# A change to a kernel

A Trainium2 kernel in Tile. Each change is traced through the code before it is run; then its result is given, and at the end why.

## The inputs

From the reference program:

~~~python
D_MODEL = 1024
BATCH = 1
SEQ = 512
DEPTH = 1
ATT_HEADS = 16
ATT_KV_HEADS = 2
ATT_HEAD_DIM = 64
WINDOW = 128
ATT_BLOCK = 128
SSD_EXPAND = 2
SSD_D_INNER = SSD_EXPAND * D_MODEL
SSD_HEAD_DIM = 64
SSD_HEADS = SSD_D_INNER // SSD_HEAD_DIM
SSD_GROUPS = 4
SSD_STATE = 128
SSD_CONV = 4
SSD_CHUNK = 128
FFN_HIDDEN = -(-8 * D_MODEL // (3 * 256)) * 256
LN_EPS = 1e-5
RMS_EPS = 1e-5
DEEPNORM_ALPHA = (2 * DEPTH) ** 0.25
DEEPNORM_BETA = (8 * DEPTH) ** -0.25
Q_DIM = ATT_HEADS * ATT_HEAD_DIM
KV_DIM = ATT_KV_HEADS * ATT_HEAD_DIM
BC_DIM = SSD_GROUPS * SSD_STATE
CONV_DIM = SSD_D_INNER + 2 * BC_DIM
IN_SIZES = (Q_DIM, KV_DIM, KV_DIM, SSD_D_INNER, SSD_D_INNER, BC_DIM, BC_DIM, SSD_HEADS, 2 * D_MODEL)
IN_DIM = sum(IN_SIZES)
kernel_name = 'hybrid_ssd_swa_sink_alibi_deepnorm'
~~~

The reference program's inputs, by name, type and shape:

~~~text
x: float32 [1, 512, 1024]
ln_in_g: float32 [1024]
ln_in_b: float32 [1024]
w_in: float32 [1, 1024, 8480]
conv_w: float32 [1, 4, 3072]
conv_b: float32 [1, 3072]
dt_bias: float32 [1, 32]
a_log: float32 [1, 32]
d_skip: float32 [1, 32]
ssd_norm_w: float32 [1, 2048]
att_sinks: float32 [1, 16]
w_ssd_out: float32 [1, 2048, 1024]
w_att_out: float32 [1, 1024, 1024]
w_mix_out: float32 [1, 1024, 1024]
ln_mix_g: float32 [1, 1024]
ln_mix_b: float32 [1, 1024]
w_ffn_gate: float32 [1, 1024, 2816]
w_ffn_up: float32 [1, 1024, 2816]
w_ffn_down: float32 [1, 2816, 1024]
ln_ffn_g: float32 [1, 1024]
ln_ffn_b: float32 [1, 1024]
~~~

## The kernel

This version passes the check below.

~~~python
from contextlib import ExitStack
import numpy as np
import concourse.bass as bass
import concourse.tile as tile
from concourse import mybir
from concourse.masks import make_identity
from concourse._compat import with_exitstack
F32 = mybir.dt.float32
F32R = mybir.dt.float32r
I32 = mybir.dt.int32
AF = mybir.ActivationFunctionType
ALU = mybir.AluOpType
AX = mybir.AxisListType
P = 128
S = 512
D = 1024
NT = S // P
KD = D // P
NQ = 8
NG = 4
NH = 32
NF = 22
EPS = 1e-5
ALPHA = 2.0 ** 0.25
BIG = 1e30
RAW = 4
F_ATT = (2.0, 2.0, 2.0, 4.0, 2.5)
F_SSD = ((6.0, 6.0, 6.0), (6.0, 6.0, 6.0), (6.0, 6.0, 6.0), (5.0, 5.0, 5.0))
F_END = (12.0, 3.0)
U_K, U_V, U_Q = 0, 1, 2
U_XBC = 10
U_Z = 34
U_GA = 50
U_GB = 58
U_YB = 66
U_YA = 74
U_MIX = 90
U_FG = 98
U_FU = 120
U_FD = 142
N_UNITS = 164
C_CW = 0
C_CB = 96
C_DS = 120
C_NW = 136
C_DTB = 152
C_LN = 153
N_COLS = 201
@with_exitstack
def kernel_body(
    ctx: ExitStack,
    tc: tile.TileContext,
    x: bass.AP,
    wall: bass.AP,
    wdt: bass.AP,
    pcol: bass.AP,
    a_log: bass.AP,
    sinks: bass.AP,
    ln_in: bass.AP,
    ln_mix: bass.AP,
    ln_ffn: bass.AP,
    out: bass.AP,
):
    nc = tc.nc
    ctx.enter_context(tc.manual_schedule(engines={mybir.EngineType.PE}))
    PSUM = bass.MemoryType.PSUM
    def pool(name, bufs=1, **kw):
        return tc.tile_pool(name=name, bufs=bufs, reuse_waits="tile", **kw)
    const = ctx.enter_context(pool("const"))
    wp = ctx.enter_context(pool("wp"))
    dram = ctx.enter_context(tc.tile_pool(name="dram", bufs=1, space=bass.MemoryType.DRAM))
    ident = const.tile([P, P], F32, name="ident")
    make_identity(nc, ident)
    tri = const.tile([P, P], F32, name="tri")
    nc.gpsimd.memset(tri, 1.0)
    nc.gpsimd.affine_select(
        out=tri, in_=tri, pattern=[[1, P]], compare_op=ALU.is_ge, fill=0.0,
        base=0, channel_multiplier=-1,
    )
    ones = const.tile([P, P], F32, name="ones")
    nc.gpsimd.memset(ones, 1.0)
    eps_t = const.tile([P, 1], F32, name="eps_t")
    nc.gpsimd.memset(eps_t, EPS)
    pc = const.tile([P, N_COLS], F32, name="pc")
    al_b = const.tile([P, NH], F32, name="al_b")
    snk = const.tile([P, 16], F32, name="snk")
    nsnk = const.tile([P, 16], F32, name="nsnk")
    class Units:
        def __init__(self, order, ahead, slots):
            self.order, self.ahead, self.slots = order, ahead, slots
            self.raws, self.split, self.nload, self.nsplit, self.pos = {}, {}, 0, 0, 0
        def load(self, upto):
            while self.nload < min(upto, len(self.order)):
                w = wp.tile([P, D], F32, name="w_raw", tag="w_raw", bufs=RAW)
                nc.sync.dma_start(out=w, in_=wall[self.order[self.nload]])
                self.raws[self.nload] = w
                self.nload += 1
        def prepare(self, upto, eng=None):
            while self.nsplit < min(upto, len(self.order)):
                self.load(self.nsplit + RAW)
                w = self.raws.pop(self.nsplit)
                pl, tag, bufs = self.slots(self.order[self.nsplit])
                hi = pl.tile([P, D], F32R, name="w_hi", tag=tag + "h", bufs=bufs)
                lo = pl.tile([P, D], F32R, name="w_lo", tag=tag + "l", bufs=bufs)
                nc.scalar.copy(out=hi, in_=w)
                (eng or nc.vector).tensor_sub(out=lo, in0=w, in1=hi.bitcast(F32))
                self.split[self.nsplit] = (hi, lo)
                self.nsplit += 1
        def next(self, unit, kt=KD, ahead=None):
            assert self.order[self.pos] == unit, (self.pos, self.order[self.pos], unit)
            self.prepare(self.pos + (self.ahead if ahead is None else ahead))
            hi, lo = self.split.pop(self.pos)
            self.pos += 1
            return tuple(a.rearrange("p (k n) -> p k n", k=kt) for a in (hi, lo))
    def mm3(ps, lhs, rhs, start, stop):
        (lh, ll), (rh, rl) = lhs, rhs
        nc.tensor.matmul(ps, lh, rh, start=start, stop=False)
        nc.tensor.matmul(ps, lh, rl, start=False, stop=False)
        nc.tensor.matmul(ps, ll, rh, start=False, stop=stop)
    class Filler:
        def __init__(self):
            self.q, self.done, self.owed = [], set(), 0.0
        def add(self, name, gen):
            self.q.append((name, gen))
        def step(self):
            while self.q:
                name, gen = self.q[0]
                try:
                    next(gen)
                    return True
                except StopIteration:
                    self.q.pop(0)
                    self.done.add(name)
            return False
        def fill(self, us):
            self.owed += us / 0.65
            while self.owed >= 1.0 and self.step():
                self.owed -= 1.0
            self.owed = min(self.owed, 1.0)
        def need(self, name):
            while name not in self.done:
                if not self.step():
                    assert name in self.done, name
                self.owed -= 1.0
    def ln_stats(pl, src):
        st = pl.tile([P, 2, 6], F32, name="ln_st", tag="ln_st", bufs=2)
        for i in range(2):
            nc.vector.bn_stats(out=st[:, i], in_=src[:, i * 512:(i + 1) * 512])
        mv = pl.tile([P, 2], F32, name="ln_mv", tag="ln_mv", bufs=3)
        nc.vector.bn_aggr(out=mv, in_=st)
        rs = pl.tile([P, 1], F32, name="ln_rs", tag="ln_rs", bufs=3)
        nc.scalar.activation(rs, mv[:, 1:2], AF.Sqrt, bias=eps_t, scale=1.0)
        return mv[:, 0:1], rs
    def normalize(src, mean, rs):
        nc.vector.tensor_scalar(
            out=src, in0=src, scalar1=mean, scalar2=rs, op0=ALU.subtract, op1=ALU.mult)
    def affine(src, dst, gb):
        nc.gpsimd.tensor_mul(dst, src, gb[:, 0])
        nc.gpsimd.tensor_add(dst, dst, gb[:, 1])
    def load_gb(gb, ap):
        nc.sync.dma_start(out=gb, in_=ap.unsqueeze(0).broadcast_to([P, 2, D]))
    def transposed_k(pp, f, srcs, k, ln, hi, lo, lo_eng):
        n = len(srcs) * P
        ps = pp.tile([P, n], F32, name="ps_tr", tag="ax")
        for i, t in enumerate(srcs):
            nc.tensor.transpose(ps[:, i * P:(i + 1) * P], t[:, k * P:(k + 1) * P], ident)
        g = pc[:, C_LN + 16 * ln + k:C_LN + 16 * ln + k + 1]
        b = pc[:, C_LN + 16 * ln + 8 + k:C_LN + 16 * ln + 8 + k + 1]
        nc.scalar.activation(hi, ps, AF.Identity, bias=b, scale=g)
        nc.vector.tensor_scalar(out=f, in0=ps, scalar1=g, scalar2=b, op0=ALU.mult, op1=ALU.add)
        lo_eng.tensor_sub(out=lo, in0=f, in1=hi.bitcast(F32))
    def split_to(hi, lo, src):
        nc.scalar.copy(out=hi, in_=src)
        nc.vector.tensor_sub(out=lo, in0=src, in1=hi.bitcast(F32))
    h_d = dram.tile([S, D], F32, name="h_d")
    a_d = dram.tile([P, P], F32, name="a_d")
    e_d = dram.tile([P, P], F32, name="e_d")
    def xbc(g):
        return [U_XBC + 16 + g, U_XBC + 20 + g] + [U_XBC + 4 * g + t for t in range(4)]
    x0 = xbc(0)
    order = [U_K, U_V, U_Q, U_Q + 1, U_Q + 2]
    for t in range(3, NQ):
        order += [x0.pop(0), U_Q + t]
    order += x0
    order += [U_GB + f for f in range(KD)]
    order += [U_YB + f for f in range(KD)]
    for g in range(NG):
        if g + 1 < NG:
            order += xbc(g + 1)
        order += [U_Z + 4 * g + t for t in range(4)]
        if g > 0:
            order += [U_YA + 4 * (g - 1) + i for i in range(4)]
    order += [U_GA, U_GA + 1, U_GA + 2, U_GA + 3, U_YA + 12, U_YA + 13,
              U_GA + 4, U_GA + 5, U_YA + 14, U_GA + 6, U_GA + 7, U_YA + 15]
    units = Units(order, 3, lambda u: (wp, "w_", 3))
    p1 = ctx.enter_context(ExitStack())
    ph1 = p1.enter_context(pool("ph1"))
    psA = p1.enter_context(tc.tile_pool(name="psA", bufs=3, space=PSUM))
    psX = p1.enter_context(tc.tile_pool(name="psX", bufs=5, space=PSUM))
    hT_hi = ph1.tile([P, KD, S], F32R, name="hT_hi")
    hT_lo = ph1.tile([P, KD, S], F32R, name="hT_lo")
    x_sb = ph1.tile([P, NT, D], F32, name="x_sb", tag="tB")
    filler = Filler()
    fill, need = filler.fill, filler.need
    def axt(shape, name):
        return psX.tile(shape, F32, name=name, tag="ax")
    def acc_tile(name):
        return psA.tile([P, S], F32, name=name, tag="mm")
    def product(unit, a_hi, a_lo, evac):
        ps = acc_tile("ps_mm")
        hi, lo = units.next(unit)
        for k in range(KD):
            mm3(ps, (hi[:, k], lo[:, k]), (a_hi[:, k], a_lo[:, k]), k == 0, k == KD - 1)
            if k == KD - 1:
                evac(ps)
            yield
    def cols(t):
        return t.rearrange("p (g j c t) -> p g j c t", g=NG, j=2, c=NT)
    dtv = const.tile([P, P], F32, name="dtv")
    dec = const.tile([P, P], F32, name="dec")
    cdec = const.tile([P, P], F32, name="cdec")
    nac = const.tile([P, P], F32, name="nac")
    def dt_chain(w, ps):
        dtr = w[0:NH, 0:S]
        xd, ee, ss, s2, pl, dA, acT, eT, ea = (w[:, (4 + i) * P:(5 + i) * P] for i in range(9))
        ea = ea[:, 0:NH]
        nc.scalar.activation(dtr, ps[0:NH], AF.Identity, bias=pc[0:NH, C_DTB:C_DTB + 1], scale=1.0)
        yield
        pst = axt([P, NT, NH], "ps_dtT")
        for c in range(NT):
            nc.tensor.transpose(pst[:, c], dtr[:, c * P:(c + 1) * P], ident[0:NH, 0:NH])
        xd5 = cols(xd)
        pst5 = pst.rearrange("p c (g t j) -> p g j c t", g=NG, t=4)
        for g in range(NG):
            nc.vector.tensor_copy(xd5[:, g], pst5[:, g])
        nc.vector.scalar_tensor_tensor(out=ee, in0=xd, scalar=-1.0, in1=xd, op0=ALU.mult, op1=ALU.min)
        nc.scalar.activation(ee, ee, AF.Exp)
        nc.vector.tensor_scalar_add(ss, ee, 2.0)
        nc.vector.reciprocal(ss, ss)
        nc.vector.tensor_mul(ss, ss, ee)
        nc.vector.tensor_mul(s2, ss, ss)
        nc.vector.tensor_scalar_mul(pl, s2, 1.0 / 17.0)
        for n in range(7, 0, -1):
            nc.vector.scalar_tensor_tensor(
                out=pl, in0=pl, scalar=1.0 / (2 * n + 1), in1=s2, op0=ALU.add, op1=ALU.mult)
        nc.vector.scalar_tensor_tensor(out=pl, in0=pl, scalar=1.0, in1=ss, op0=ALU.add, op1=ALU.mult)
        nc.vector.tensor_scalar_max(xd, xd, 0.0)
        nc.vector.scalar_tensor_tensor(out=dtv, in0=pl, scalar=2.0, in1=xd, op0=ALU.mult, op1=ALU.add)
        nc.scalar.activation(ea, al_b, AF.Exp)
        ea5 = ea.rearrange("p (g t j) -> p g j t", g=NG, t=4)
        dA5, dt5 = cols(dA), cols(dtv)
        for g in range(NG):
            for j in range(2):
                nc.vector.scalar_tensor_tensor(
                    out=dA5[:, g, j], in0=dt5[:, g, j], scalar=-1.0,
                    in1=ea5[:, g, j].unsqueeze(1).broadcast_to([P, NT, 4]), op0=ALU.mult, op1=ALU.mult)
        yield
        ps1 = axt([P, P], "ps_ac")
        nc.tensor.matmul(ps1, tri, dA, start=True, stop=True)
        ps2 = axt([P, P], "ps_tot")
        nc.tensor.matmul(ps2, ones, dA, start=True, stop=True)
        ps3 = axt([P, P], "ps_acT")
        nc.tensor.matmul(ps3, dA, tri, start=True, stop=True)
        nc.vector.tensor_scalar_mul(nac, ps1, -1.0)
        nc.scalar.activation(cdec, ps2, AF.Exp)
        nc.vector.tensor_add(dec, ps2, nac)
        nc.scalar.activation(dec, dec, AF.Exp)
        nc.vector.tensor_copy(acT, ps3)
        nc.scalar.activation(eT, ps3, AF.Exp)
        nc.gpsimd.dma_start(out=a_d, in_=acT)
        nc.gpsimd.dma_start(out=e_d, in_=eT)
        yield
    xbc_t = {}
    def g_xbc(g, i):
        if i < 2:
            unit_i = 16 + 4 * i + g
            dst = ph1.tile([P, S], F32, name="bc_f", tag="bc", bufs=4)
        else:
            unit_i = 4 * g + i - 2
            dst = ph1.tile([P, S], F32, name="xs_f", tag="xs", bufs=8)
        xbc_t[g, i] = dst
        def evac(ps):
            acc = ph1.tile([P, S], F32, name="cacc", tag="cacc", bufs=2)
            cw = C_CW + 4 * unit_i
            nc.scalar.activation(
                acc, ps, AF.Identity, bias=pc[:, C_CB + unit_i:C_CB + unit_i + 1], scale=pc[:, cw + 3:cw + 4])
            for d in range(1, 4):
                nc.vector.scalar_tensor_tensor(
                    out=acc[:, d:], in0=ps[:, :S - d], scalar=pc[:, cw + 3 - d:cw + 4 - d],
                    in1=acc[:, d:], op0=ALU.mult, op1=ALU.add)
            nc.scalar.activation(dst, acc, AF.Silu)
        yield from product(U_XBC + unit_i, hT_hi, hT_lo, evac)
    at_stack = ExitStack()
    at = at_stack.enter_context(pool("att", side="right"))
    ln_t = at.tile([P, 4, D], F32, name="ln_t", tag="attT_lo")
    wdt_sb = at.tile([P, KD, NH], F32, name="wdt_sb")
    wdt_hi = at.tile([P, KD, NH], F32R, name="wdt_hi")
    wdt_lo = at.tile([P, KD, NH], F32R, name="wdt_lo")
    kd = [at.tile([P, S], F32, name=f"kd{i}") for i in range(2)]
    vT = at.tile([P, S], F32, name="vT")
    v_sb = at.tile([P, NT, P], F32, name="v_sb")
    q_t = {}
    def evac_q(t, ps):
        q_t[t] = at.tile([P, S], F32, name="q_f", tag="q_f", bufs=3)
        nc.scalar.mul(out=q_t[t], in_=ps, mul=0.125)
    def g_q(t):
        yield from product(U_Q + t, hT_hi, hT_lo, lambda ps: evac_q(t, ps))
    def g_gb(f):
        yield from product(
            U_GB + f, hT_hi, hT_lo, lambda ps: nc.scalar.activation(tB[:, f], ps, AF.Sigmoid))
    def g_yb(f):
        yield from product(
            U_YB + f, attT_hi, attT_lo,
            lambda ps: nc.vector.tensor_tensor(out=tB[:, f], in0=tB[:, f], in1=ps, op=ALU.mult))
    def scores(t):
        kv, q = t // 4, q_t[t]
        bp = at.tile([P, 2, 2 * P], F32, name="bp", tag="bp", bufs=2)
        for j in range(2):
            nc.vector.tensor_scalar_mul(bp[:, j], relm, -(2.0 ** (-0.5 * (2 * t + j + 1))))
        sc = at.tile([P, 2, 7, P], F32, name="sc", tag="sc", bufs=2)
        for j in range(2):
            js = slice(64 * j, 64 * j + 64)
            for half in range(2):
                ps = axt([P, 2, 2 * P], "ps_sc")
                for i in range(2):
                    n = 2 * half + i
                    k0 = max(n - 1, 0) * P
                    k1 = (n + 1) * P
                    nc.tensor.matmul(
                        ps[:, i, 2 * P - (k1 - k0):], q[js, n * P:(n + 1) * P], kd[kv][js, k0:k1],
                        start=True, stop=True)
                if half == 0:
                    nc.vector.tensor_tensor(out=sc[:, j, 0], in0=ps[:, 0, P:], in1=bp[:, j, P:], op=ALU.add)
                    nc.vector.tensor_tensor(
                        out=sc[:, j, 1:3].rearrange("p b k -> p (b k)"),
                        in0=ps[:, 1], in1=bp[:, j], op=ALU.add)
                else:
                    nc.vector.tensor_tensor(
                        out=sc[:, j, 3:7].rearrange("p (n b) k -> p n (b k)", n=2),
                        in0=ps, in1=bp[:, j].unsqueeze(1).broadcast_to([P, 2, 2 * P]), op=ALU.add)
            if j == 0:
                yield
        nm = at.tile([P, 2, NT], F32, name="nm", tag="nm", bufs=2)
        nc.vector.tensor_reduce(out=nm[:, :, 0:1], in_=sc[:, :, 0:1], op=ALU.max, axis=AX.X, negate=True)
        for j in range(2):
            nc.vector.tensor_reduce(
                out=nm[:, j, 1:4], in_=sc[:, j, 1:7].rearrange("p (n b) k -> p n (b k)", n=3),
                op=ALU.max, axis=AX.X, negate=True)
        sk = slice(2 * t, 2 * t + 2)
        nc.vector.tensor_tensor(
            out=nm, in0=nm, in1=nsnk[:, sk].unsqueeze(2).broadcast_to([P, 2, NT]), op=ALU.min)
        es = at.tile([P, 2, NT], F32, name="es", tag="es", bufs=2)
        nc.vector.tensor_tensor(
            out=es, in0=nm, in1=snk[:, sk].unsqueeze(2).broadcast_to([P, 2, NT]), op=ALU.add)
        nc.scalar.activation(es, es, AF.Exp)
        sm = at.tile([P, 2, NT], F32, name="sm", tag="sm", bufs=2)
        for j in range(2):
            for n in range(NT):
                a = sc[:, j, max(2 * n - 1, 0):2 * n + 1]
                nc.scalar.activation(
                    a, a, AF.Exp, bias=nm[:, j, n:n + 1], scale=1.0, accum_out=sm[:, j, n:n + 1])
        nc.vector.tensor_add(sm, sm, es)
        nc.vector.reciprocal(sm, sm)
        for j in range(2):
            nc.vector.tensor_scalar_mul(sc[:, j, 0], sc[:, j, 0], sm[:, j, 0:1])
            a = sc[:, j, 1:7].rearrange("p (n b) k -> p n (b k)", n=3)
            nc.gpsimd.tensor_tensor(
                out=a, in0=a, in1=sm[:, j, 1:4].unsqueeze(2).broadcast_to([P, 3, 2 * P]), op=ALU.mult)
        att_p[t] = sc
        yield
    att_p = {}
    def weighted_values(t):
        kv, sc = t // 4, att_p.pop(t)
        pT = at.tile([P, 2, 7, P], F32, name="pT", tag="pT", bufs=1)
        for j in range(2):
            for b0, b1 in ((0, 4), (4, 7)):
                ps = axt([P, 4, P], "ps_pt")
                for b in range(b0, b1):
                    nc.tensor.transpose(ps[:, b - b0], sc[:, j, b], ident)
                if b0 == 0:
                    nc.scalar.copy(out=pT[:, j, b0:b1], in_=ps[:, 0:b1 - b0])
                else:
                    nc.vector.tensor_copy(pT[:, j, b0:b1], ps[:, 0:b1 - b0])
            yield
        ps = axt([P, S], "ps_o")
        for n in (0, 2, 1, 3):
            w = min(2, NT - n)
            for j in range(2):
                nc.tensor.matmul(
                    ps[64 * j:64 * j + 64, n * P:(n + w) * P], v_sb[:, n, kv * 64:kv * 64 + 64],
                    pT[:, j, 2 * n:2 * n + w].rearrange("p b k -> p (b k)"),
                    start=(n == 0), stop=(n == NT - 1))
        split_to(attT_hi[:, t], attT_lo[:, t], ps)
        yield
    x0 = [(0, i) for i in range(6)]
    filler.add("q1", g_q(1))
    filler.add("q2", g_q(2))
    for t in range(3, NQ):
        filler.add(("x",) + x0[0], g_xbc(*x0.pop(0)))
        filler.add(f"q{t}", g_q(t))
    filler.add("x0", g_xbc(*x0.pop(0)))
    for f in range(KD):
        filler.add("gb", g_gb(f))
    for ti in range(NT):
        nc.sync.dma_start(out=x_sb[:, ti], in_=x[ti * P:(ti + 1) * P])
    nc.sync.dma_start(out=wdt_sb, in_=wdt)
    nc.sync.dma_start(out=pc, in_=pcol)
    units.load(3)
    gb1 = ln_t[:, 0:2]
    load_gb(gb1, ln_in)
    w = [(wdt_hi, wdt_lo)]
    ps = [axt([P, S], "ps_dt")] + [acc_tile("ps_mm") for _ in range(3)]
    ps[0] = ps[0][0:NH]
    f_t = at.tile([P, 3, S], F32, name="f_t", tag="sc", bufs=2)
    x_t = [x_sb[:, ti] for ti in range(NT)]
    def hT_tile(k):
        transposed_k(psX, f_t[:, k % 3], x_t, k, 0, hT_hi[:, k], hT_lo[:, k], nc.vector)
    with tc.manual_schedule(engines={mybir.EngineType.DVE, mybir.EngineType.Activation}):
        st = {0: ln_stats(at, x_t[0])}
        for ti in range(NT):
            if ti + 1 < NT:
                st[ti + 1] = ln_stats(at, x_t[ti + 1])
            else:
                split_to(wdt_hi, wdt_lo, wdt_sb)
            mv, rs = st[ti]
            nc.vector.reciprocal(rs, rs)
            normalize(x_t[ti], mv, rs)
        units.prepare(1)
        hT_tile(0)
        units.prepare(2, nc.gpsimd)
        hT_tile(1)
        units.prepare(3)
        w += [units.next(u, ahead=0) for u in (U_K, U_V, U_Q)]
        for k in range(KD):
            for o in range(4):
                mm3(ps[o], [a[:, k] for a in w[o]], (hT_hi[:, k], hT_lo[:, k]), k == 0, k == KD - 1)
            if k + 2 < KD:
                hT_tile(k + 2)
    for ti in range(NT):
        ht = ln_t[:, 2 + ti % 2]
        affine(x_sb[:, ti], ht, gb1)
        nc.gpsimd.dma_start(out=h_d[ti * P:(ti + 1) * P], in_=ht)
    rel_i = at.tile([P, 2 * P], I32, name="rel_i")
    nc.gpsimd.iota(rel_i, pattern=[[-1, 2 * P]], base=P, channel_multiplier=1)
    relm = at.tile([P, 2 * P], F32, name="relm")
    nc.vector.tensor_copy(relm, rel_i)
    nc.gpsimd.affine_select(
        out=relm, in_=relm, pattern=[[-1, 2 * P]], compare_op=ALU.is_ge, fill=BIG,
        base=P, channel_multiplier=1,
    )
    nc.gpsimd.affine_select(
        out=relm, in_=relm, pattern=[[1, 2 * P]], compare_op=ALU.is_ge, fill=BIG,
        base=-1, channel_multiplier=-1,
    )
    nc.sync.dma_start(out=al_b, in_=a_log.unsqueeze(0).broadcast_to([P, NH]))
    nc.sync.dma_start(out=snk, in_=sinks.unsqueeze(0).broadcast_to([P, 16]))
    nc.vector.tensor_scalar_mul(nsnk, snk, -1.0)
    dtc = dt_chain(at.tile([P, 14 * P], F32, name="dt_w", tag="pT"), ps[0])
    next(dtc)
    nc.scalar.copy(out=kd[0][0:64], in_=ps[1][0:64])
    nc.scalar.copy(out=kd[1][64:128], in_=ps[1][64:128])
    nc.gpsimd.dma_start(out=kd[0][64:128], in_=kd[0][0:64])
    nc.gpsimd.dma_start(out=kd[1][0:64], in_=kd[1][64:128])
    evac_q(0, ps[3])
    nc.scalar.copy(out=vT, in_=ps[2])
    fill(2.6)
    next(dtc)
    psv = axt([P, NT, P], "ps_vt")
    for c in range(NT):
        nc.tensor.transpose(psv[:, c], vT[:, c * P:(c + 1) * P], ident)
    nc.vector.tensor_copy(v_sb, psv)
    fill(4.0)
    s0 = scores(0)
    next(s0)
    fill(2.0)
    next(s0)
    fill(3.0)
    tB = ph1.tile([P, KD, S], F32, name="tB", tag="tB")
    attT_hi = at.tile([P, NQ, S], F32R, name="attT_hi")
    attT_lo = at.tile([P, NQ, S], F32R, name="attT_lo", tag="attT_lo")
    for t in range(NQ):
        if t + 1 < NQ:
            need(f"q{t + 1}")
            s1 = scores(t + 1)
            next(s1)
            fill(F_ATT[0])
            next(s1)
        else:
            s1 = None
            fill(F_ATT[0])
        fill(F_ATT[1])
        if t == 0:
            next(dtc)
        wv = weighted_values(t)
        next(wv)
        fill(F_ATT[2])
        next(wv)
        fill(F_ATT[3])
        next(wv)
        fill(F_ATT[4])
    for f in range(KD):
        filler.add("yb", g_yb(f))
    need("gb")
    while "yb" not in filler.done or any(n == "yb" for n, _ in filler.q):
        filler.step()
    at_stack.close()
    ya_stack = p1.enter_context(ExitStack())
    l2 = ya_stack.enter_context(pool("l2"))
    yacc = l2.tile([P, KD, S], F32, name="yacc")
    ssd_stack = ExitStack()
    sd = ssd_stack.enter_context(pool("ssd", side="right"))
    ar = a_d.rearrange("(g j c t) l -> g c j (t l)", g=NG, j=2, c=NT)
    er = e_d.rearrange("(g j c t) l -> g c j (t l)", g=NG, j=2, c=NT)
    dt5, dec5, cd5, nac5 = cols(dtv), cols(dec), cols(cdec), cols(nac)
    z_t, y_t, yn_t, L_t, E_t, a_t, h_t = {}, {}, {}, {}, {}, {}, {}
    def ssd_pre(i):
        g, c = divmod(i, NT)
        L = sd.tile([P, 2, 4, P], F32, name="L", tag="L", bufs=3)
        L_t[i] = L
        nc.sync.dma_start(
            out=L.rearrange("p j t l -> p j (t l)"),
            in_=ar[g, c].unsqueeze(0).broadcast_to([P, 2, 4 * P]))
        if c > 0:
            E = sd.tile([P, 4, P], F32, name="E", tag="E", bufs=2)
            E_t[i] = E
            for j in range(2):
                nc.sync.dma_start(
                    out=E[64 * j:64 * j + 64].rearrange("p t l -> p (t l)"),
                    in_=er[g, c, j].unsqueeze(0).broadcast_to([64, 4 * P]))
        for j in range(2):
            nc.gpsimd.tensor_tensor(
                out=L[:, j], in0=L[:, j], in1=nac5[:, g, j, c].unsqueeze(2).broadcast_to([P, 4, P]), op=ALU.add)
        Lf = L.rearrange("p j t l -> p (j t) l")
        nc.gpsimd.affine_select(
            out=Lf, in_=Lf, pattern=[[0, 8], [1, P]], compare_op=ALU.is_ge, fill=-BIG,
            base=0, channel_multiplier=-1)
        nc.scalar.activation(L, L, AF.Exp)
    def ssd_a(i):
        g, c = divmod(i, NT)
        cs = slice(c * P, (c + 1) * P)
        b_f, c_f = xbc_t[g, 0], xbc_t[g, 1]
        xs = [xbc_t[g, 2 + t] for t in range(4)]
        if c == 0:
            y = sd.tile([P, 4, S], F32, name="y_g", tag="y_g", bufs=1)
            y_t[g] = y
            for t in range(4):
                nc.scalar.mul(out=y[:, t], in_=xs[t], mul=pc[:, C_DS + 4 * g + t:C_DS + 4 * g + t + 1])
        L = L_t[i]
        ps = axt([P, P], "ps_cb")
        nc.tensor.matmul(ps, b_f[:, cs], c_f[:, cs], start=True, stop=True)
        cb = sd.tile([P, P], F32, name="cb", tag="cb", bufs=2)
        nc.scalar.copy(out=cb, in_=ps)
        Lf = L.rearrange("p j t l -> p (j t) l")
        nc.vector.tensor_tensor(out=Lf, in0=Lf, in1=cb.unsqueeze(1).broadcast_to([P, 8, P]), op=ALU.mult)
        ps = axt([P, 4, 2, 64], "ps_x")
        for t in range(4):
            nc.tensor.transpose(ps[:, t].rearrange("p j d -> p (j d)"), xs[t][:, cs], ident)
        X = sd.tile([P, 4, 2, 64], F32, name="X", tag="X", bufs=2)
        for j in range(2):
            nc.vector.tensor_tensor(
                out=X[:, :, j], in0=ps[:, :, j],
                in1=dt5[:, g, j, c].unsqueeze(2).broadcast_to([P, 4, 64]), op=ALU.mult)
        bt = Xd = None
        if c < NT - 1:
            ps = axt([P, P], "ps_bt")
            nc.tensor.transpose(ps, b_f[:, cs], ident)
            bt = sd.tile([P, P], F32, name="bt", tag="bt", bufs=2)
            nc.scalar.copy(out=bt, in_=ps)
            Xd = sd.tile([P, 4, 2, 64], F32, name="Xd", tag="Xd", bufs=2)
            for j in range(2):
                nc.gpsimd.tensor_tensor(
                    out=Xd[:, :, j], in0=X[:, :, j],
                    in1=dec5[:, g, j, c].unsqueeze(2).broadcast_to([P, 4, 64]), op=ALU.mult)
        a_t[i] = (X, bt, Xd)
    def ssd_b(i):
        g, c = divmod(i, NT)
        cs = slice(c * P, (c + 1) * P)
        y, c_f, L = y_t[g], xbc_t[g, 1], L_t.pop(i)
        X, bt, Xd = a_t.pop(i)
        h_prev = h_t.pop(g, None)
        if c < NT - 1:
            pss = axt([P, 4, 2, 64], "ps_st")
            nc.tensor.matmul(
                pss.rearrange("p t j d -> p (t j d)"), bt, Xd.rearrange("p t j d -> p (t j d)"),
                start=True, stop=True)
            h = sd.tile([P, 4, 2, 64], F32, name="h_st", tag="h_st", bufs=2)
            h_t[g] = h
            if c == 0:
                nc.scalar.copy(out=h, in_=pss)
            else:
                for j in range(2):
                    nc.gpsimd.tensor_tensor(
                        out=h[:, :, j], in0=h_prev[:, :, j],
                        in1=cd5[:, g, j, c].unsqueeze(2).broadcast_to([P, 4, 64]), op=ALU.mult)
                nc.vector.tensor_add(h, h, pss)
        if c > 0:
            pso = axt([P, 4, P], "ps_yo")
            for t in range(4):
                nc.tensor.matmul(
                    pso[:, t], h_prev[:, t].rearrange("p j d -> p (j d)"), c_f[:, cs], start=True, stop=True)
            yo = sd.tile([P, 4, P], F32, name="yo", tag="tmp", bufs=3)
            nc.vector.tensor_mul(yo, pso, E_t.pop(i))
            nc.gpsimd.tensor_add(y[:, :, cs], y[:, :, cs], yo)
        yield
        psd = axt([P, 4, P], "ps_yd")
        for t in range(4):
            for j in range(2):
                nc.tensor.matmul(
                    psd[64 * j:64 * j + 64, t], X[:, t, j], L[:, j, t], start=True, stop=True)
        nc.vector.tensor_add(y[:, :, cs], y[:, :, cs], psd)
        yield
    def g_z(g, t):
        def evac(ps):
            z = sd.tile([P, S], F32, name="z", tag="z", bufs=4)
            nc.scalar.activation(z, ps, AF.Silu)
            z_t[g, t] = z
        yield from product(U_Z + 4 * g + t, hT_hi, hT_lo, evac)
    def gate_norm(g):
        y = y_t[g]
        sq = sd.tile([P, S], F32, name="sq", tag="sq")
        for t in range(4):
            nc.vector.tensor_mul(y[:, t], y[:, t], z_t.pop((g, t)))
            if t == 0:
                nc.scalar.square(out=sq, in_=y[:, t])
            else:
                s1 = sd.tile([P, S], F32, name="s1", tag="tmp", bufs=3)
                nc.scalar.square(out=s1, in_=y[:, t])
                nc.gpsimd.tensor_add(sq, sq, s1)
        yield
        ps = axt([P, NT], "ps_ms")
        for c in range(NT):
            nc.tensor.matmul(ps[:, c:c + 1], sq[:, c * P:(c + 1) * P], ones[:, 0:1], start=True, stop=True)
        r = sd.tile([P, NT], F32, name="r", tag="r", bufs=2)
        nc.scalar.activation(r, ps, AF.Sqrt, bias=eps_t, scale=1.0 / 512.0)
        nc.vector.reciprocal(r, r)
        yield
        psb = axt([P, S], "ps_rb")
        for c in range(NT):
            nc.tensor.matmul(
                psb[:, c * P:(c + 1) * P], r[:, c:c + 1].broadcast_to([P, P]), ident, start=True, stop=True)
        yh = l2.tile([P, 4, S], F32R, name="yh", tag="yh", bufs=1)
        yl = l2.tile([P, 4, S], F32R, name="yl", tag="yl", bufs=1)
        for t in range(4):
            i = 4 * g + t
            nc.vector.scalar_tensor_tensor(
                out=y[:, t], in0=y[:, t], scalar=pc[:, C_NW + i:C_NW + i + 1], in1=psb,
                op0=ALU.mult, op1=ALU.mult)
            split_to(yh[:, t], yl[:, t], y[:, t])
        yn_t[g] = (yh, yl)
        yield
    def g_ya(g, i, evac):
        ps = [acc_tile("ps_mm"), acc_tile("ps_mm")]
        hi, lo = units.next(U_YA + 4 * g + i, 4)
        yh, yl = yn_t[g]
        for u in range(2):
            us = slice(u * P, (u + 1) * P)
            for k in range(4):
                mm3(ps[u], (hi[:, k, us], lo[:, k, us]), (yh[:, k], yl[:, k]), k == 0, k == 3)
                if k == 3:
                    evac(2 * i + u, ps[u])
                yield
    def evac_ya(g):
        def evac(f, ps):
            if g == 0:
                nc.scalar.copy(out=yacc[:, f], in_=ps)
            else:
                nc.vector.tensor_add(yacc[:, f], yacc[:, f], ps)
        return evac
    sga = {}
    def g_ga(f):
        def evac(ps):
            sga[f] = ph1.tile([P, S], F32, name="sga", tag="xs", bufs=8)
            nc.scalar.activation(sga[f], ps, AF.Sigmoid)
            nc.gpsimd.tensor_mul(yacc[:, f], yacc[:, f], sga[f])
            nc.gpsimd.tensor_add(yacc[:, f], yacc[:, f], tB[:, f])
        yield from product(U_GA + f, hT_hi, hT_lo, evac)
    def add_stage(g):
        if g + 1 < NG:
            for i in range(6):
                filler.add(f"x{g + 1}", g_xbc(g + 1, i))
        for t in range(4):
            filler.add(f"z{g}{t}", g_z(g, t))
        if g > 0:
            for i in range(4):
                filler.add(f"ya{g - 1}{i}", g_ya(g - 1, i, evac_ya(g - 1)))
        if g == NG - 1:
            for f in range(4):
                filler.add(f"ga{f}", g_ga(f))
    def all_done(prefix):
        while any(str(n).startswith(prefix) for n, _ in filler.q):
            filler.step()
    ssd_pre(0)
    ssd_pre(1)
    ssd_a(0)
    fill(4.0)
    norm = iter(())
    for i in range(NG * NT):
        g, c = divmod(i, NT)
        if c == 0 and g > 0:
            norm = gate_norm(g - 1)
            next(norm)
        if c == 0:
            add_stage(g)
        f0, f1, f2 = F_SSD[g]
        if i + 2 < NG * NT:
            ssd_pre(i + 2)
        if i + 1 < NG * NT:
            if c == NT - 1:
                all_done(f"x{g + 1}")
            ssd_a(i + 1)
        fill(f0)
        b = ssd_b(i)
        next(b)
        fill(f1)
        next(norm, None)
        next(b)
        fill(f2)
        next(norm, None)
        if c == NT - 1:
            all_done(f"z{g}")
            if g > 0:
                all_done(f"ya{g - 1}")
    norm = gate_norm(NG - 1)
    next(norm)
    fill(F_END[0])
    next(norm)
    fill(F_END[1])
    next(norm)
    ssd_stack.close()
    r3s = ExitStack()
    r3 = r3s.enter_context(pool("r3", side="right"))
    mT_hi = r3.tile([P, KD, S], F32R, name="mT_hi")
    mT_lo = r3.tile([P, KD, S], F32R, name="mT_lo")
    def evac_mix(f, ps):
        s = sga.pop(f)
        nc.vector.tensor_mul(s, s, ps)
        nc.vector.tensor_add(s, s, yacc[:, f])
        split_to(mT_hi[:, f], mT_lo[:, f], s)
    all_done("ga")
    filler.add("e", g_ya(3, 0, evac_mix))
    filler.add("e", g_ya(3, 1, evac_mix))
    filler.add("e", g_ga(4))
    filler.add("e", g_ga(5))
    filler.add("e", g_ya(3, 2, evac_mix))
    filler.add("e", g_ga(6))
    filler.add("e", g_ga(7))
    filler.add("e", g_ya(3, 3, evac_mix))
    all_done("e")
    p1.close()
    order = [U_MIX + k for k in range(KD)] * 2
    order += [U_FG, U_FU, U_FG + 1, U_FU + 1]
    for f in range(2, NF):
        order += [U_FG + f, U_FU + f, U_FD + f - 2]
    order += [U_FD + NF - 2, U_FD, U_FD + NF - 1] + [U_FD + f for f in range(1, NF)]
    ph2 = ctx.enter_context(pool("ph2"))
    units = Units(
        order, 3, lambda u: (ph2, "wf_", 4) if U_FG <= u < U_FD else (wp, "w_", 3))
    h2 = ph2.tile([P, NT, D], F32, name="h2")
    h2T_hi = ph2.tile([P, KD, S], F32R, name="h2T_hi")
    h2T_lo = ph2.tile([P, KD, S], F32R, name="h2T_lo")
    psn = ctx.enter_context(ExitStack())
    psX = psn.enter_context(tc.tile_pool(name="psN", bufs=2, space=PSUM, side="right"))
    psm = ctx.enter_context(ExitStack())
    ps0 = psm.enter_context(tc.tile_pool(name="psM0", bufs=2, space=PSUM))
    ps1 = psm.enter_context(tc.tile_pool(name="psM1", bufs=4, space=PSUM))
    gb2 = ph2.tile([P, 2, D], F32, name="gb2", tag="ln_gb")
    load_gb(gb2, ln_mix)
    res = []
    for ti in range(NT):
        hr = r3.tile([P, D], F32, name="h_r", tag="h_r", bufs=4)
        nc.scalar.dma_start(out=hr, in_=h_d[ti * P:(ti + 1) * P])
        res.append(hr)
    def h2T_tile(half, k):
        cs = slice(256 * half, 256 * half + 256)
        transposed_k(
            psX, r3.tile([P, 256], F32, name="ln_f", tag="ln_f", bufs=3), [res[2 * half], res[2 * half + 1]], k, 1, h2T_hi[:, k, cs], h2T_lo[:, k, cs],
            nc.vector if k % 2 else nc.gpsimd)
    for half in range(2):
        toks = (2 * half, 2 * half + 1)
        acc = {}
        for ti in toks:
            pp = ps0 if ti == 1 else ps1
            acc[ti] = [pp.tile([P, S], F32, name="ps_mix", tag="mm") for _ in range(2)]
        for k in range(KD):
            hi, lo = units.next(U_MIX + k, 2)
            for ti in toks:
                ts = slice(ti * P, (ti + 1) * P)
                for o in range(2):
                    mm3(acc[ti][o], (mT_hi[:, k, ts], mT_lo[:, k, ts]), (hi[:, o], lo[:, o]),
                        k == 0, k == KD - 1)
            if half == 1 and k == 5:
                units.prepare(2 * KD + 4)
            if half == 1 and k >= 4:
                h2T_tile(0, 2 * (k - 4))
                h2T_tile(0, 2 * (k - 4) + 1)
        for ti in toks:
            hr = res[ti]
            for o in range(2):
                os = slice(o * 512, (o + 1) * 512)
                nc.vector.scalar_tensor_tensor(
                    out=hr[:, os], in0=hr[:, os], scalar=ALPHA, in1=acc[ti][o], op0=ALU.mult, op1=ALU.add)
            mean, rs = ln_stats(r3, hr)
            nc.vector.reciprocal(rs, rs)
            normalize(hr, mean, rs)
    psm.close()
    psF = ctx.enter_context(tc.tile_pool(name="psF", bufs=4, space=PSUM))
    def ff_product(ps, w, cs):
        hi, lo = w
        for k in range(KD):
            mm3(ps[:, cs], (hi[:, k], lo[:, k]), (h2T_hi[:, k, cs], h2T_lo[:, k, cs]), k == 0, k == KD - 1)
    first = []
    for i, u in enumerate((U_FG, U_FU, U_FG + 1, U_FU + 1)):
        first.append((psF.tile([P, S], F32, name="ps_ff", tag="mm"), units.next(u, ahead=4 - i)))
    for ps, w in first:
        ff_product(ps, w, slice(0, 256))
    for k in range(KD):
        h2T_tile(1, k)
    for ps, w in first:
        ff_product(ps, w, slice(256, 512))
    for ti in range(NT):
        affine(res[ti], h2[:, ti], gb2)
    psn.close()
    r3s.close()
    psD = ctx.enter_context(tc.tile_pool(name="psD", bufs=4, space=PSUM))
    r4 = ctx.enter_context(pool("r4", side="right"))
    hB_hi = r4.tile([P, NF, S // 2], F32R, name="hB_hi")
    hB_lo = r4.tile([P, NF, S // 2], F32R, name="hB_lo")
    gb3 = ph2.tile([P, 2, D], F32, name="gb3", tag="ln_gb")
    load_gb(gb3, ln_ffn)
    hA = {}
    def hidden(f, pg, pu):
        sg = r4.tile([P, S], F32, name="sgf", tag="sgf", bufs=2)
        nc.scalar.activation(sg, pg, AF.Silu)
        nc.vector.tensor_mul(sg, sg, pu)
        hA_hi = r4.tile([P, S // 2], F32R, name="hA_hi", tag="hA_hi", bufs=3)
        hA_lo = r4.tile([P, S // 2], F32R, name="hA_lo", tag="hA_lo", bufs=3)
        split_to(hA_hi, hA_lo, sg[:, 0:256])
        split_to(hB_hi[:, f], hB_lo[:, f], sg[:, 256:512])
        hA[f] = (hA_hi, hA_lo)
    def down(ps, hl, f, o, wd):
        hi, lo = wd
        mm3(ps, hl, (hi[:, o], lo[:, o]), f == 0, f == NF - 1)
    def cut(hl, i):
        return tuple(a[:, i * P:(i + 1) * P] for a in hl)
    def final(ti, acc):
        y = r4.tile([P, D], F32, name="y_o", tag="y_o", bufs=2)
        for o in range(2):
            os = slice(o * 512, (o + 1) * 512)
            nc.vector.scalar_tensor_tensor(
                out=y[:, os], in0=h2[:, ti, os], scalar=ALPHA, in1=acc[o], op0=ALU.mult, op1=ALU.add)
        mean, rs = ln_stats(r4, y)
        nc.vector.reciprocal(rs, rs)
        for o in range(2):
            os = slice(o * 512, (o + 1) * 512)
            nc.vector.scalar_tensor_tensor(
                out=y[:, os], in0=y[:, os], scalar=mean, in1=gb3[:, 0, os], op0=ALU.subtract, op1=ALU.mult)
            nc.vector.scalar_tensor_tensor(
                out=y[:, os], in0=y[:, os], scalar=rs, in1=gb3[:, 1, os], op0=ALU.mult, op1=ALU.add)
            nc.sync.dma_start(out=out[ti * P:(ti + 1) * P, os], in_=y[:, os])
    accA = [[psD.tile([P, S], F32, name="ps_da", tag="dn") for _ in range(2)] for _ in range(2)]
    def down_a(f):
        wd = units.next(U_FD + f, 2)
        hl = hA.pop(f)
        for i in range(2):
            for o in range(2):
                down(accA[i][o], cut(hl, i), f, o, wd)
    def down_b(f):
        wd = units.next(U_FD + f, 2)
        for i in range(2):
            for o in range(2):
                down(accB[i][o], cut((hB_hi[:, f], hB_lo[:, f]), i), f, o, wd)
    hidden(0, first[0][0], first[1][0])
    hidden(1, first[2][0], first[3][0])
    for f in range(2, NF):
        pss = []
        for u in (U_FG, U_FU):
            ps = psF.tile([P, S], F32, name="ps_ff", tag="mm")
            ff_product(ps, units.next(u + f), slice(0, S))
            pss.append(ps)
        hidden(f, *pss)
        down_a(f - 2)
    down_a(NF - 2)
    accB = [[psF.tile([P, S], F32, name="ps_db", tag="mm") for _ in range(2)] for _ in range(2)]
    down_b(0)
    down_a(NF - 1)
    for i in range(2):
        final(i, accA[i])
    for f in range(1, NF - 3):
        down_b(f)
    last = [(f, units.next(U_FD + f, 2)) for f in range(NF - 3, NF)]
    for i in range(2):
        for o in range(2):
            for f, wd in last:
                down(accB[i][o], cut((hB_hi[:, f], hB_lo[:, f]), i), f, o, wd)
        final(2 + i, accB[i])
_INS = ['x', 'wall', 'wdt', 'pcol', 'a_log', 'sinks', 'ln_in', 'ln_mix', 'ln_ffn']
_OUTS = [((512, 1024), 'float32')]
def _layout(inp):
    a = {k: np.asarray(v) for k, v in inp.items()}
    w_in = a['w_in'][0]
    def tiles(w, k):
        n = 1024 // k
        kk = w.shape[0] // P
        return w.reshape(kk // k, k, P, w.shape[1] // n, n).transpose(0, 3, 2, 1, 4).reshape(-1, P, 1024)
    o = 0
    part = {}
    for name, size in (('q', 1024), ('k', 128), ('v', 128), ('z', 2048), ('xs', 2048), ('b', 512),
                       ('c', 512), ('dt', 32), ('ga', 1024), ('gb', 1024)):
        part[name] = w_in[:, o:o + size]
        o += size
    wall = np.concatenate(
        [tiles(part[n], 8) for n in ('k', 'v', 'q', 'xs', 'b', 'c', 'z', 'ga', 'gb')]
        + [tiles(a['w_att_out'][0], 8), tiles(a['w_ssd_out'][0], 4), a['w_mix_out'][0].reshape(8, P, 1024),
           tiles(a['w_ffn_gate'][0], 8), tiles(a['w_ffn_up'][0], 8), a['w_ffn_down'][0].reshape(22, P, 1024)])
    wdt = part['dt'].reshape(8, P, 32).transpose(1, 0, 2)
    cw = a['conv_w'][0].reshape(4, 24, P).transpose(2, 1, 0).reshape(P, 96)
    cb = a['conv_b'][0].reshape(24, P).T
    ds = np.repeat(a['d_skip'][0].reshape(16, 2), 64, axis=1).T
    nw = a['ssd_norm_w'][0].reshape(16, P).T
    dtb = np.tile(a['dt_bias'][0], 4).reshape(P, 1)
    lns = [a['ln_in_g'], a['ln_in_b'], a['ln_mix_g'][0], a['ln_mix_b'][0], a['ln_ffn_g'][0], a['ln_ffn_b'][0]]
    pcol = np.concatenate([cw, cb, ds, nw, dtb] + [v.reshape(8, P).T for v in lns], axis=1)
    return {
        'x': a['x'][0], 'wall': wall, 'wdt': wdt, 'pcol': pcol, 'a_log': a['a_log'][0],
        'sinks': a['att_sinks'][0],
        'ln_in': np.stack([a['ln_in_g'], a['ln_in_b']]),
        'ln_mix': np.stack([a['ln_mix_g'][0], a['ln_mix_b'][0]]),
        'ln_ffn': np.stack([a['ln_ffn_g'][0], a['ln_ffn_b'][0]]),
    }
def kernel(**inputs):
    import numpy as _np
    import concourse.bacc as _bacc
    import concourse.tile as _tile
    from concourse import mybir as _mybir
    from concourse.bass_utils import run_bass_kernel_spmd as _run
    laid = _layout(inputs)
    nc = _bacc.Bacc("TRN2", target_bir_lowering=False, num_devices=1)
    arrays, args = {}, []
    for name in _INS:
        a = _np.ascontiguousarray(laid[name])
        arrays[f"in_{name}_dram"] = a
        args.append(nc.dram_tensor(f"in_{name}_dram", a.shape, _mybir.dt.from_np(a.dtype), kind="ExternalInput").ap())
    for i, (shape, dtype) in enumerate(_OUTS):
        dt = _mybir.dt.from_np(_np.dtype(dtype))
        args.append(nc.dram_tensor(f"out_{i}_dram", shape, dt, kind="ExternalOutput").ap())
    with _tile.TileContext(nc) as tc:
        kernel_body(tc, *args)
    r = _run(nc, [arrays], core_ids=[0])
    got = tuple(r.results[0][f"out_{i}_dram"] for i in range(len(_OUTS)))
    return got[0].reshape(1, 512, 1024)
~~~

## The check

Each version is built for the chip and then run in the instruction-level simulator with its race detector on. The run must end, and the outputs must be finite and agree with the reference within bounds. A version can fail by a data race, a semaphore race, a deadlock, NaN or inf, wrong values, a read of memory that it has not written, or a refusal by the build. The simulator fills memory that was never written with NaN and refuses most reads of bytes that still belong to an earlier tile. Tile gives a tile its slot at its first write; tiles of one tag take their slots in the order in which the code first writes them, while other ready work may be reordered; a deadlock over slots is found when the kernel is built.

## Change 1, to the kernel above

~~~diff
--- before.py
+++ after.py
@@ -23,10 +23,11 @@
 EPS = 1e-5
 ALPHA = 2.0 ** 0.25
 BIG = 1e30
+LAST = 7
 RAW = 4
 F_ATT = (2.0, 2.0, 2.0, 4.0, 2.5)
 F_SSD = ((6.0, 6.0, 6.0), (6.0, 6.0, 6.0), (6.0, 6.0, 6.0), (5.0, 5.0, 5.0))
-F_END = (12.0, 3.0)
+F_END = (12.0, 4.0, 8.0)
 U_K, U_V, U_Q = 0, 1, 2
 U_XBC = 10
 U_Z = 34
@@ -99,11 +100,11 @@
             while self.nsplit < min(upto, len(self.order)):
                 self.load(self.nsplit + RAW)
                 w = self.raws.pop(self.nsplit)
-                pl, tag, bufs = self.slots(self.order[self.nsplit])
+                pl, tag, bufs = self.slots(self.nsplit, self.order[self.nsplit])
                 hi = pl.tile([P, D], F32R, name="w_hi", tag=tag + "h", bufs=bufs)
                 lo = pl.tile([P, D], F32R, name="w_lo", tag=tag + "l", bufs=bufs)
                 nc.scalar.copy(out=hi, in_=w)
-                (eng or nc.vector).tensor_sub(out=lo, in0=w, in1=hi.bitcast(F32))
+                self.last = (eng or nc.vector).tensor_sub(out=lo, in0=w, in1=hi.bitcast(F32))
                 self.split[self.nsplit] = (hi, lo)
                 self.nsplit += 1
         def next(self, unit, kt=KD, ahead=None):
@@ -159,7 +160,7 @@
         nc.gpsimd.tensor_add(dst, dst, gb[:, 1])
     def load_gb(gb, ap):
         nc.sync.dma_start(out=gb, in_=ap.unsqueeze(0).broadcast_to([P, 2, D]))
-    def transposed_k(pp, f, srcs, k, ln, hi, lo, lo_eng):
+    def transposed_k(pp, f, srcs, k, ln, hi, lo, lo_eng, on_act=False):
         n = len(srcs) * P
         ps = pp.tile([P, n], F32, name="ps_tr", tag="ax")
         for i, t in enumerate(srcs):
@@ -167,8 +168,11 @@
         g = pc[:, C_LN + 16 * ln + k:C_LN + 16 * ln + k + 1]
         b = pc[:, C_LN + 16 * ln + 8 + k:C_LN + 16 * ln + 8 + k + 1]
         nc.scalar.activation(hi, ps, AF.Identity, bias=b, scale=g)
-        nc.vector.tensor_scalar(out=f, in0=ps, scalar1=g, scalar2=b, op0=ALU.mult, op1=ALU.add)
-        lo_eng.tensor_sub(out=lo, in0=f, in1=hi.bitcast(F32))
+        if on_act:
+            nc.scalar.activation(f, ps, AF.Identity, bias=b, scale=g)
+        else:
+            nc.vector.tensor_scalar(out=f, in0=ps, scalar1=g, scalar2=b, op0=ALU.mult, op1=ALU.add)
+        return lo_eng.tensor_sub(out=lo, in0=f, in1=hi.bitcast(F32))
     def split_to(hi, lo, src):
         nc.scalar.copy(out=hi, in_=src)
         nc.vector.tensor_sub(out=lo, in0=src, in1=hi.bitcast(F32))
@@ -190,9 +194,8 @@
         order += [U_Z + 4 * g + t for t in range(4)]
         if g > 0:
             order += [U_YA + 4 * (g - 1) + i for i in range(4)]
-    order += [U_GA, U_GA + 1, U_GA + 2, U_GA + 3, U_YA + 12, U_YA + 13,
-              U_GA + 4, U_GA + 5, U_YA + 14, U_GA + 6, U_GA + 7, U_YA + 15]
-    units = Units(order, 3, lambda u: (wp, "w_", 3))
+    order += [U_GA + f for f in range(KD)] + [U_YA + 12 + i for i in range(4)]
+    units = Units(order, 3, lambda i, u: (wp, "w_", 3))
     p1 = ctx.enter_context(ExitStack())
     ph1 = p1.enter_context(pool("ph1"))
     psA = p1.enter_context(tc.tile_pool(name="psA", bufs=3, space=PSUM))
@@ -224,7 +227,7 @@
         dtr = w[0:NH, 0:S]
         xd, ee, ss, s2, pl, dA, acT, eT, ea = (w[:, (4 + i) * P:(5 + i) * P] for i in range(9))
         ea = ea[:, 0:NH]
-        nc.scalar.activation(dtr, ps[0:NH], AF.Identity, bias=pc[0:NH, C_DTB:C_DTB + 1], scale=1.0)
+        first = nc.scalar.activation(dtr, ps[0:NH], AF.Identity, bias=pc[0:NH, C_DTB:C_DTB + 1], scale=1.0)
         yield
         pst = axt([P, NT, NH], "ps_dtT")
         for c in range(NT):
@@ -246,7 +249,8 @@
         nc.vector.scalar_tensor_tensor(out=pl, in0=pl, scalar=1.0, in1=ss, op0=ALU.add, op1=ALU.mult)
         nc.vector.tensor_scalar_max(xd, xd, 0.0)
         nc.vector.scalar_tensor_tensor(out=dtv, in0=pl, scalar=2.0, in1=xd, op0=ALU.mult, op1=ALU.add)
-        nc.scalar.activation(ea, al_b, AF.Exp)
+        with tc.issue_after(first.ins):
+            nc.scalar.activation(ea, al_b, AF.Exp)
         ea5 = ea.rearrange("p (g t j) -> p g j t", g=NG, t=4)
         dA5, dt5 = cols(dA), cols(dtv)
         for g in range(NG):
@@ -414,7 +418,7 @@
     f_t = at.tile([P, 3, S], F32, name="f_t", tag="sc", bufs=2)
     x_t = [x_sb[:, ti] for ti in range(NT)]
     def hT_tile(k):
-        transposed_k(psX, f_t[:, k % 3], x_t, k, 0, hT_hi[:, k], hT_lo[:, k], nc.vector)
+        return transposed_k(psX, f_t[:, k % 3], x_t, k, 0, hT_hi[:, k], hT_lo[:, k], nc.vector)
     with tc.manual_schedule(engines={mybir.EngineType.DVE, mybir.EngineType.Activation}):
         st = {0: ln_stats(at, x_t[0])}
         for ti in range(NT):
@@ -428,6 +432,7 @@
         units.prepare(1)
         hT_tile(0)
         units.prepare(2, nc.gpsimd)
+        pool_ins = units.last
         hT_tile(1)
         units.prepare(3)
         w += [units.next(u, ahead=0) for u in (U_K, U_V, U_Q)]
@@ -435,15 +440,20 @@
             for o in range(4):
                 mm3(ps[o], [a[:, k] for a in w[o]], (hT_hi[:, k], hT_lo[:, k]), k == 0, k == KD - 1)
             if k + 2 < KD:
-                hT_tile(k + 2)
-    for ti in range(NT):
-        ht = ln_t[:, 2 + ti % 2]
-        affine(x_sb[:, ti], ht, gb1)
-        nc.gpsimd.dma_start(out=h_d[ti * P:(ti + 1) * P], in_=ht)
+                dve_ins = hT_tile(k + 2)
+    with tc.issue_after(pool_ins.ins):
+        for ti in range(NT):
+            ht = ln_t[:, 2 + ti % 2]
+            affine(x_sb[:, ti], ht, gb1)
+            nc.gpsimd.dma_start(out=h_d[ti * P:(ti + 1) * P], in_=ht)
     rel_i = at.tile([P, 2 * P], I32, name="rel_i")
+    relm = at.tile([P, 2 * P], F32, name="relm")
     nc.gpsimd.iota(rel_i, pattern=[[-1, 2 * P]], base=P, channel_multiplier=1)
-    relm = at.tile([P, 2 * P], F32, name="relm")
-    nc.vector.tensor_copy(relm, rel_i)
+    nc.sync.dma_start(out=al_b, in_=a_log.unsqueeze(0).broadcast_to([P, NH]))
+    nc.sync.dma_start(out=snk, in_=sinks.unsqueeze(0).broadcast_to([P, 16]))
+    with tc.issue_after(dve_ins.ins):
+        nc.vector.tensor_copy(relm, rel_i)
+        nc.vector.tensor_scalar_mul(nsnk, snk, -1.0)
     nc.gpsimd.affine_select(
         out=relm, in_=relm, pattern=[[-1, 2 * P]], compare_op=ALU.is_ge, fill=BIG,
         base=P, channel_multiplier=1,
@@ -452,9 +462,6 @@
         out=relm, in_=relm, pattern=[[1, 2 * P]], compare_op=ALU.is_ge, fill=BIG,
         base=-1, channel_multiplier=-1,
     )
-    nc.sync.dma_start(out=al_b, in_=a_log.unsqueeze(0).broadcast_to([P, NH]))
-    nc.sync.dma_start(out=snk, in_=sinks.unsqueeze(0).broadcast_to([P, 16]))
-    nc.vector.tensor_scalar_mul(nsnk, snk, -1.0)
     dtc = dt_chain(at.tile([P, 14 * P], F32, name="dt_w", tag="pT"), ps[0])
     next(dtc)
     nc.scalar.copy(out=kd[0][0:64], in_=ps[1][0:64])
@@ -684,7 +691,7 @@
             for i in range(4):
                 filler.add(f"ya{g - 1}{i}", g_ya(g - 1, i, evac_ya(g - 1)))
         if g == NG - 1:
-            for f in range(4):
+            for f in range(KD):
                 filler.add(f"ga{f}", g_ga(f))
     def all_done(prefix):
         while any(str(n).startswith(prefix) for n, _ in filler.q):
@@ -726,6 +733,7 @@
     next(norm)
     fill(F_END[1])
     next(norm)
+    fill(F_END[2])
     ssd_stack.close()
     r3s = ExitStack()
     r3 = r3s.enter_context(pool("r3", side="right"))
@@ -737,14 +745,8 @@
         nc.vector.tensor_add(s, s, yacc[:, f])
         split_to(mT_hi[:, f], mT_lo[:, f], s)
     all_done("ga")
-    filler.add("e", g_ya(3, 0, evac_mix))
-    filler.add("e", g_ya(3, 1, evac_mix))
-    filler.add("e", g_ga(4))
-    filler.add("e", g_ga(5))
-    filler.add("e", g_ya(3, 2, evac_mix))
-    filler.add("e", g_ga(6))
-    filler.add("e", g_ga(7))
-    filler.add("e", g_ya(3, 3, evac_mix))
+    for i in range(4):
+        filler.add("e", g_ya(3, i, evac_mix))
     all_done("e")
     p1.close()
     order = [U_MIX + k for k in range(KD)] * 2
@@ -754,7 +756,8 @@
     order += [U_FD + NF - 2, U_FD, U_FD + NF - 1] + [U_FD + f for f in range(1, NF)]
     ph2 = ctx.enter_context(pool("ph2"))
     units = Units(
-        order, 3, lambda u: (ph2, "wf_", 4) if U_FG <= u < U_FD else (wp, "w_", 3))
+        order, 3,
+        lambda i, u: (ph2, "wf_", 4) if U_FG <= u < U_FD or 0 < len(order) - i - 3 <= 4 else (wp, "w_", 3))
     h2 = ph2.tile([P, NT, D], F32, name="h2")
     h2T_hi = ph2.tile([P, KD, S], F32R, name="h2T_hi")
     h2T_lo = ph2.tile([P, KD, S], F32R, name="h2T_lo")
@@ -772,9 +775,9 @@
         res.append(hr)
     def h2T_tile(half, k):
         cs = slice(256 * half, 256 * half + 256)
-        transposed_k(
-            psX, r3.tile([P, 256], F32, name="ln_f", tag="ln_f", bufs=3), [res[2 * half], res[2 * half + 1]], k, 1, h2T_hi[:, k, cs], h2T_lo[:, k, cs],
-            nc.vector if k % 2 else nc.gpsimd)
+        return transposed_k(
+            psX, r3.tile([P, 256], F32, name="ln_f", tag="ln_f", bufs=3), [res[2 * half], res[2 * half + 1]], k, 1,
+            h2T_hi[:, k, cs], h2T_lo[:, k, cs], nc.gpsimd, on_act=True)
     for half in range(2):
         toks = (2 * half, 2 * half + 1)
         acc = {}
@@ -814,11 +817,12 @@
     for ps, w in first:
         ff_product(ps, w, slice(0, 256))
     for k in range(KD):
-        h2T_tile(1, k)
+        pool_ins = h2T_tile(1, k)
     for ps, w in first:
         ff_product(ps, w, slice(256, 512))
-    for ti in range(NT):
-        affine(res[ti], h2[:, ti], gb2)
+    with tc.issue_after(pool_ins.ins):
+        for ti in range(NT):
+            affine(res[ti], h2[:, ti], gb2)
     psn.close()
     r3s.close()
     psD = ctx.enter_context(tc.tile_pool(name="psD", bufs=4, space=PSUM))
@@ -883,11 +887,11 @@
     accB = [[psF.tile([P, S], F32, name="ps_db", tag="mm") for _ in range(2)] for _ in range(2)]
     down_b(0)
     down_a(NF - 1)
-    for i in range(2):
-        final(i, accA[i])
-    for f in range(1, NF - 3):
+    for f in range(1, NF - LAST):
         down_b(f)
-    last = [(f, units.next(U_FD + f, 2)) for f in range(NF - 3, NF)]
+        if f in (4, 9):
+            final(f // 5, accA[f // 5])
+    last = [(f, units.next(U_FD + f, 2, ahead=LAST - f + NF - LAST)) for f in range(NF - LAST, NF)]
     for i in range(2):
         for o in range(2):
             for f, wd in last:
~~~

### Trace

1. The diff in order.
- `LAST = 7` is new; `F_END` gets a third value.
- `slots` now takes an index and a unit; `prepare` stores `self.last`.
- `transposed_k` gains `on_act` and returns its last subtraction.
- Order: all eight `U_GA` units now precede `U_YA + 12..15`.
- `dt_chain`: the `ea` exponential is queued behind `first`.
- `hT_tile` returns; `pool_ins` and `dve_ins` are kept; the `affine` loop, the `relm` copy and `nsnk` sit in `issue_after` blocks, and the `al_b`/`snk` DMAs move up.
- The filler queue gets `ga0..7` in stage 3; a third `fill` is added; the "e" list shrinks to four `g_ya`.
- The second `Units` places four late units in `wf_`.
- `h2T_tile` uses ScalarE for `f` and GpSimd for `lo`; `affine` with `gb2` is queued.
- Tail: `final` on `accA` moves into the `down_b` loop, and the last group grows from 3 to 7 units.

2. Does the filler request units in the listed order? Stage 3 has no x units, so it queues z3 (4 units), ya2 (4), ga0..7. The order list for g=3 gives `U_Z + 12..15`, then `U_YA + 8..11`, then `U_GA + 0..7`, then `U_YA + 12..15`. The "e" loop asks for `g_ya(3, 0..3)`, and `all_done("ga")` runs first. The assertion in `next` holds at every position.

3. `sga[f]` uses tag `xs`, `bufs=8`, shared with `xs_f`. sga 0..3 follow group 2's four tiles; sga 4..7 take group 3's. Could sga4 be traced before the last reader of `xbc_t[3, 2..5]`, leaving PE behind a wait on its own later transpose? Each fill of 5.0 owes about 7.7 steps, so one trip of i gives about 23. z3 takes 32 steps, ya2 takes 32, each ga 8, so sga4's evacuation is step 104. `ssd_a(15)` is traced at the start of i=14, after about 46 steps. The loop ends near 92, inside ga3. All readers of group 3's tiles are in place before sga4; the slot waits point backwards only.

4. Is `yacc[:, f]` complete when ga multiplies it? ya0, ya1 and ya2 lie ahead of ga0 in the queue, and `evac_ya` covers f = 0..7 through `2 * i + u`. `tB` was finished by the yb loop. `evac_mix` then pops `sga[f]` for f = 0..7, all created by `all_done("ga")`. `F_END` sums to 24, about 37 steps, against about 36 remaining; if the queue empties, `step` returns False and `fill` stops. `g_ya(3, ...)` is not queued until `yn_t[3]` exists. Its `yh`/`yl` single slot waits for group 2's matmuls, which PE has already passed since `all_done("ya2")` ran at i=15.

5. Does evacuating ga inside the `ssd` lifetime touch a closed pool? `sga` is in `ph1`, `yacc` in `l2`, and weights in `wp`. All three stay open beyond `ssd_stack.close()`.

6. The `issue_after` edges. `units.prepare(2, nc.gpsimd)` runs its loop once (nsplit 1 to 2), so `units.last` is a GpSimd instruction, taken before `prepare(3)` overwrites the attribute. It needs unit 1's raw load, the ScalarE copy and a free `w_` slot; none depends on `affine`. The edge cannot close a cycle. `dve_ins` ends as `hT_tile(7)`'s VectorE subtraction (k=5); it needs PE transposes 7 and ScalarE's write, neither needing `relm` or `nsnk`. `first` needs `ps_dt` and `pc`, while the later exponential needs `al_b` alone. Edges without a semaphore add order; Tile's own data dependencies remain.

7. Moved writers: `snk` is loaded by DMA before `nsnk` is computed; `al_b` is still loaded before `dt_chain` is advanced to its exponential; `iota` precedes the copy into `relm`, which precedes both `affine_select` calls. `scores(0)` comes after all of them. No read precedes its write in the traced order.

8. The new ScalarE write: `nc.scalar.activation(f, ps, AF.Identity, bias=b, scale=g)` reads fp32 PSUM and writes fp32 SBUF, with `[P, 1]` pointers from `pc`. The Trainium skill's ScalarE page gives `func(scale * in + bias)`, so the value matches the multiply-add that it replaces. GpSimd then subtracts `f` and `hi`, both in SBUF; it never touches PSUM, which the PSUM page forbids it. `ln_f` keeps `bufs=3`, and `psN` keeps two banks, each read by ScalarE alone. Same-engine reads of one bank need no bank-collision guard.

9. The second queue edge: `pool_ins` is `h2T_tile(1, 7)`'s GpSimd subtraction. It depends on PE transposes placed ahead of the second half of `ff_product`; PE there does not wait for `affine`. `res[ti]` is only read by the transposes and `affine`, so delaying `affine` does no damage. `r4` reuses `r3`'s space after those reads, under Tile's waits, and those reads do not depend on `hidden`.

10. The last weights. The second order has 16 + 4 + 60 + 3 + 21 = 104 entries; FD 1..21 are indices 83..103. `0 < 104 - i - 3 <= 4` selects i = 97..100, which are f = 15..18. f = 19..21 go to `w_`. Seven live units thus hold 4 `wf_` and 3 `w_` slots exactly. The lambda reads `order` late, but the name is not rebound after it.

11. Can those allocations wait on matmuls not yet issued? At f=13, pos is 95 and `prepare(98)` makes index 97 in `wf_`; earlier gate and up units there are consumed by `ff_product`. At f=15, ahead is 7 and everything up to 104 is prepared. The three `w_` slots held f = 12, 13, 14, whose `down_b` calls are already traced on PE. For f = 21, ahead is 1. Raw tiles: each split loads to nsplit + 4, reusing the raw whose split came just before. No cycle over slots forms.

12. Accumulation: `accB` starts in `down_b(0)`, continues for f = 1..14, then f = 15..21 per bank, and stops at f = 21. Every f is used once. `final(0, accA[0])` runs after f=4 and `final(1, accA[1])` after f=9; `down_a(21)` closed those groups earlier. `accA` is in `psD` and `accB` in `psF`, hence different banks. `y_o` has two slots, and final 2 waits for final 0's output DMAs.

13. Weighing. No step yields a fault. The riskiest new access is the seven-deep weight group, closed by `0 < len(order) - i - 3 <= 4`, which splits it 4 and 3 over the declared buffers. Next is sga4 in group 3's `xs` slots, closed by the step count before `ssd_a(15)`. The residual doubt lies in scheduling edges, all of which point backwards. The forecast is a pass.

Verdict before the run: it passes the check (chance of passing: 88 in 100).

### Result

The version passed the check.

## Why change 1 passed

A near version read memory that it had not written, or went out of bounds:

~~~text
RuntimeError: Attempt to read data for sbuf tensor snk_79 (id: 12) accessed memory that's uninitialized
~~~

From that version to this one:

~~~diff
--- before.py
+++ after.py
@@ -450,4 +450,6 @@
     relm = at.tile([P, 2 * P], F32, name="relm")
     nc.gpsimd.iota(rel_i, pattern=[[-1, 2 * P]], base=P, channel_multiplier=1)
+    nc.sync.dma_start(out=al_b, in_=a_log.unsqueeze(0).broadcast_to([P, NH]))
+    nc.sync.dma_start(out=snk, in_=sinks.unsqueeze(0).broadcast_to([P, 16]))
     with tc.issue_after(dve_ins.ins):
         nc.vector.tensor_copy(relm, rel_i)
@@ -461,6 +463,4 @@
         base=-1, channel_multiplier=-1,
     )
-    nc.sync.dma_start(out=al_b, in_=a_log.unsqueeze(0).broadcast_to([P, NH]))
-    nc.sync.dma_start(out=snk, in_=sinks.unsqueeze(0).broadcast_to([P, 16]))
     dtc = dt_chain(at.tile([P, 14 * P], F32, name="dt_w", tag="pT"), ps[0])
     next(dtc)
~~~

The easiest place to break was the move of `nc.vector.tensor_scalar_mul(nsnk, snk, -1.0)` into the `issue_after(dve_ins.ins)` block, ahead of where `snk` used to be loaded. The deciding rule comes from the code and the message: a read depends only on writes traced before it, and `issue_after` adds an order behind `dve_ins`, an instruction that does not write `snk`.

In this version `nc.sync.dma_start(out=snk, ...)` is printed before that block, so Tile sees a write and then a read of `snk` and makes VectorE wait for the DMA.

The near version has the same block but keeps both DMAs after the two `affine_select` calls. There `nsnk` reads `snk` with no earlier writer traced, and the run stopped with "sbuf tensor snk_79 (id: 12) accessed memory that's uninitialized". The message names the tensor and not the reader; the reader is this multiply, the only read of `snk` traced ahead of the DMA in that version. The first hunk puts the DMAs in front and the second removes them from the old place. `al_b` moves too, but its reader, the `ea` exponential, is traced later in both versions.

In the kernel before the change the order was DMA, then `nsnk`.

On a chip. No chip run of this version is shown, and a pass in the simulator leaves that open.

The trace in hindsight. The forecast was right. Step 7 decided it: "`snk` is loaded by DMA before `nsnk` is computed", which is the line pair the near version has reversed.

Step 8 stands: with `on_act=True` both reads of each `psN` tile are ScalarE activations, and TensorE only writes it. Step 9's "`res[ti]` is only read by the transposes and `affine`" holds only after `normalize`, since the residual add, `ln_stats` and `normalize` read it earlier.

Step 11's counts stand: f = 13 is index 95, `down_b` passes 2 as `kt` so `ahead` is 3, and `prepare(98)` covers indices up to 97; the last three `w_` units before 97..100 are indices 94..96, which are f = 12, 13, 14.

The pass settles the doubt over scheduling edges for this run.

To carry over. When a computation is moved earlier or put under `issue_after`, check that each operand's writer is still traced before it, since the edge orders only against the named instruction.
